# Split load of the constant table, bf16 operands for the expert-count matmuls, and a tidier wait rule in the one-hot builder

A Trainium2 kernel in raw Bass, reviewed for correctness before it was run.

## The reference

~~~python
import math
import jax, jax.numpy as jnp
from jax import lax
import numpy as np
D_MODEL = 1024
BATCH = 1
SEQ = 256
DEPTH = 1
DEC_BATCH = 8
DEC_SEQ = 1
PAST_LEN = 2048
PAGE_SIZE = 128
SSD_HEADS = 16
SSD_HEADDIM = 64
SSD_D = SSD_HEADS * SSD_HEADDIM
SSD_GROUPS = 2
D_STATE = 128
CONV_W = 4
CONV_DIM = SSD_D + 2 * SSD_GROUPS * D_STATE
SSD_CHUNK = 64
HG_HEADS = 8
HG_DK = 128
HG_DV = 128
HG_D = HG_HEADS * HG_DV
HG_CHUNK = 32
D_MIX = SSD_D + HG_D
IN_SPLITS = (SSD_D, CONV_DIM, SSD_HEADS, HG_HEADS * HG_DK, HG_HEADS * HG_DK, HG_D, HG_D)
IN_COLS = sum(IN_SPLITS)
N_EGROUPS = 4
EXPERTS_PER_GROUP = 4
N_EXPERTS = N_EGROUPS * EXPERTS_PER_GROUP
EXPERT_FF = 512
TOP_K = 2
PLE_DIM = 256
EPS = 1e-6
kernel_name = 'hybrid_ssd_hgrn2_hmoe_decode_step'
def _rms_unit(x):
    x32 = x.astype(jnp.float32)
    return x32 * lax.rsqrt(jnp.mean(x32 * x32, axis=-1, keepdims=True) + EPS)
def rmsnorm(x, w):
    return (_rms_unit(x) * w.astype(jnp.float32)).astype(x.dtype)
def causal_dwconv(x, buf, w, b):
    xp = jnp.concatenate([buf.astype(x.dtype), x], axis=1)
    out = lax.conv_general_dilated(
        xp, w[:, None, :].astype(x.dtype), window_strides=(1,), padding='VALID',
        dimension_numbers=('NWC', 'WIO', 'NWC'), feature_group_count=x.shape[-1])
    return out + b.astype(x.dtype), xp[:, -(CONV_W - 1):]
def _segsum(a):
    T = a.shape[-1]
    ar = jnp.broadcast_to(a[..., :, None], a.shape + (T,))
    ar = jnp.where(jnp.tril(jnp.ones((T, T), bool), -1), ar, 0.0)
    cs = jnp.cumsum(ar, axis=-2)
    return jnp.where(jnp.tril(jnp.ones((T, T), bool)), cs, -jnp.inf)
def _pad_seq(t, pad):
    return jnp.pad(t, [(0, 0), (0, pad)] + [(0, 0)] * (t.ndim - 2))
def ssd_chunked(x, dt, a_head, b_in, c_in, h0):
    bsz, L, H, P = x.shape
    Q = min(SSD_CHUNK, L)
    nc = -(-L // Q)
    pad = nc * Q - L
    rep = H // b_in.shape[2]
    bh = jnp.repeat(b_in, rep, axis=2)
    ch = jnp.repeat(c_in, rep, axis=2)
    N = bh.shape[-1]
    xdt = x * dt[..., None]
    a = dt * a_head
    xdt, a, bh, ch = (_pad_seq(t, pad) for t in (xdt, a, bh, ch))
    xdt = xdt.reshape(bsz, nc, Q, H, P)
    bh = bh.reshape(bsz, nc, Q, H, N)
    ch = ch.reshape(bsz, nc, Q, H, N)
    a = a.reshape(bsz, nc, Q, H).transpose(0, 3, 1, 2)
    a_cs = jnp.cumsum(a, axis=-1)
    lmat = jnp.exp(_segsum(a))
    y_diag = jnp.einsum('bclhn,bcshn,bhcls,bcshp->bclhp', ch, bh, lmat, xdt)
    decay_states = jnp.exp(a_cs[..., -1:] - a_cs)
    states = jnp.einsum('bclhn,bhcl,bclhp->bchpn', bh, decay_states, xdt)
    states = jnp.concatenate([h0[:, None], states], axis=1)
    chunk_a = jnp.pad(a_cs[..., -1], [(0, 0), (0, 0), (1, 0)])
    decay_chunk = jnp.exp(_segsum(chunk_a))
    new_states = jnp.einsum('bhzc,bchpn->bzhpn', decay_chunk, states)
    states_in, h_last = new_states[:, :-1], new_states[:, -1]
    y_off = jnp.einsum('bclhn,bchpn,bhcl->bclhp', ch, states_in, jnp.exp(a_cs))
    y = (y_diag + y_off).reshape(bsz, nc * Q, H, P)[:, :L]
    return y, h_last
def hgrn2_chunked(q, logf, k, v, s0):
    bsz, L, H, K = q.shape
    Q = min(HG_CHUNK, L)
    nc = -(-L // Q)
    pad = nc * Q - L
    q, logf, k, v = (_pad_seq(t, pad) for t in (q, logf, k, v))
    to_chunks = lambda t: t.reshape(bsz, nc, Q, H, t.shape[-1]).swapaxes(0, 1)
    causal = jnp.tril(jnp.ones((Q, Q), bool))[None, :, :, None, None]
    def step(s, inp):
        qc, gc, kc, vc = inp
        gcs = jnp.cumsum(gc, axis=1)
        o_inter = jnp.einsum('blhk,bhkv->blhv', qc * jnp.exp(gcs), s)
        diff = gcs[:, :, None] - gcs[:, None, :]
        decay = jnp.exp(jnp.where(causal, diff, -jnp.inf))
        attn = jnp.einsum('bihk,bjhk,bijhk->bhij', qc, kc, decay)
        o_intra = jnp.einsum('bhij,bjhv->bihv', attn, vc)
        g_last = gcs[:, -1]
        s_new = jnp.exp(g_last)[..., None] * s + jnp.einsum(
            'blhk,blhv->bhkv', kc * jnp.exp(g_last[:, None] - gcs), vc)
        return s_new, o_inter + o_intra
    s_last, o = lax.scan(step, s0, (to_chunks(q), to_chunks(logf), to_chunks(k), to_chunks(v)))
    o = o.swapaxes(0, 1).reshape(bsz, nc * Q, H, v.shape[-1])[:, :L]
    return o, s_last
def token_mixer(h, conv_buf, ssm0, hg0, lb, w_in, conv_w, conv_b, dt_bias, a_log, d_skip,
                ssd_norm_w, hg_norm_w, w_out):
    f32 = jnp.float32
    bsz, L, _ = h.shape
    offs = [int(o) for o in np.cumsum(IN_SPLITS)[:-1]]
    proj = h @ w_in
    z, xbc, dt_raw, q, f_raw, v, g = jnp.split(proj, offs, axis=-1)
    xbc, conv_new = causal_dwconv(xbc, conv_buf, conv_w, conv_b)
    xbc = jax.nn.silu(xbc)
    xs, b_in, c_in = jnp.split(xbc, [SSD_D, SSD_D + SSD_GROUPS * D_STATE], axis=-1)
    xs = xs.astype(f32).reshape(bsz, L, SSD_HEADS, SSD_HEADDIM)
    b_in = b_in.astype(f32).reshape(bsz, L, SSD_GROUPS, D_STATE)
    c_in = c_in.astype(f32).reshape(bsz, L, SSD_GROUPS, D_STATE)
    dt = jax.nn.softplus(dt_raw.astype(f32) + dt_bias.astype(f32))
    a_head = -jnp.exp(a_log.astype(f32))
    y, ssm_new = ssd_chunked(xs, dt, a_head, b_in, c_in, ssm0.astype(f32))
    y = y + d_skip.astype(f32)[:, None] * xs
    y = y.reshape(bsz, L, SSD_D) * jax.nn.silu(z.astype(f32))
    y = _rms_unit(y.reshape(bsz, L, SSD_GROUPS, SSD_D // SSD_GROUPS)).reshape(bsz, L, SSD_D)
    y = y * ssd_norm_w.astype(f32)
    f_raw = f_raw.astype(f32)
    fgate = lb + (1.0 - lb) * jax.nn.sigmoid(f_raw)
    kk = (1.0 - lb) * jax.nn.sigmoid(-f_raw)
    shp = (bsz, L, HG_HEADS, HG_DK)
    o, hg_new = hgrn2_chunked(q.astype(f32).reshape(shp), jnp.log(fgate).reshape(shp),
                              kk.reshape(shp), v.astype(f32).reshape(bsz, L, HG_HEADS, HG_DV),
                              hg0.astype(f32))
    o = _rms_unit(o).reshape(bsz, L, HG_D) * hg_norm_w.astype(f32) * jax.nn.silu(g.astype(f32))
    mixed = jnp.concatenate([y, o], axis=-1).astype(h.dtype)
    return mixed @ w_out, conv_new, ssm_new.astype(h.dtype), hg_new.astype(h.dtype)
def hier_moe(h, w_rg, b_rg, w_re, b_re, w_gate, w_up, w_down):
    f32 = jnp.float32
    bsz, L, D = h.shape
    t = h.reshape(bsz * L, D)
    glog = (t @ w_rg).astype(f32)
    gprob = jax.nn.softmax(glog, axis=-1)
    gsel = jnp.argmax(glog + b_rg.astype(f32), axis=-1)
    gw = jnp.take_along_axis(gprob, gsel[:, None], axis=-1)
    elog = (t @ w_re).astype(f32).reshape(-1, N_EGROUPS, EXPERTS_PER_GROUP)
    elog = jnp.take_along_axis(elog, gsel[:, None, None], axis=1)[:, 0]
    eprob = jax.nn.softmax(elog, axis=-1)
    _, topi = lax.top_k(elog + b_re.astype(f32)[gsel], TOP_K)
    ew = jnp.take_along_axis(eprob, topi, axis=-1)
    ew = ew / jnp.sum(ew, axis=-1, keepdims=True)
    eid = gsel[:, None] * EXPERTS_PER_GROUP + topi
    gates = jnp.sum(jax.nn.one_hot(eid, N_EXPERTS, dtype=f32) * (gw * ew)[..., None], axis=1)
    hg = jnp.einsum('nd,edf->nef', t, w_gate)
    hu = jnp.einsum('nd,edf->nef', t, w_up)
    act = jax.nn.silu(hg) * hu * gates[..., None].astype(t.dtype)
    return jnp.einsum('nef,efd->nd', act, w_down).reshape(bsz, L, D)
def trunk(x, p, ssm_in, conv_in, hg_in, W):
    f32 = jnp.float32
    lb_all = jnp.cumsum(jax.nn.softmax(W['lb_logits'].astype(f32), axis=0), axis=0)
    ssm_out, conv_out, hg_out = [], [], []
    for i in range(DEPTH):
        h = rmsnorm(x, W['norm_mix_w'][i])
        mix, conv_new, ssm_new, hg_new = token_mixer(
            h, conv_in[i], ssm_in[i], hg_in[i], lb_all[i], W['w_in'][i], W['conv_w'][i],
            W['conv_b'][i], W['dt_bias'][i], W['a_log'][i], W['d_skip'][i],
            W['ssd_norm_w'][i], W['hg_norm_w'][i], W['w_out'][i])
        x = x + mix
        x = x + hier_moe(rmsnorm(x, W['norm_ffn_w'][i]), W['w_router_group'][i],
                         W['b_router_group'][i], W['w_router_expert'][i],
                         W['b_router_expert'][i], W['w_exp_gate'][i], W['w_exp_up'][i],
                         W['w_exp_down'][i])
        gate = jax.nn.sigmoid((rmsnorm(x, W['norm_ple_w'][i]) @ W['w_ple_gate'][i]).astype(f32))
        x = x + (gate * (p[i] @ W['w_ple_proj'][i]).astype(f32)).astype(x.dtype)
        ssm_out.append(ssm_new)
        conv_out.append(conv_new)
        hg_out.append(hg_new)
    y = rmsnorm(x, W['final_norm_w'])
    return y, jnp.stack(ssm_out), jnp.stack(conv_out), jnp.stack(hg_out)
def setup_inputs(seed: int = 0) -> dict:
    key = jax.random.key(seed)
    ks = jax.random.split(key, 32)
    f32 = jnp.float32
    def nrm(k, shape, scale):
        return jax.random.normal(k, shape, f32) * scale
    dt0 = jnp.exp(jax.random.uniform(ks[10], (DEPTH, SSD_HEADS), f32,
                                     math.log(1e-3), math.log(1e-1)))
    return {
        'x_prompt': nrm(ks[0], (BATCH, SEQ, D_MODEL), 1.0),
        'x_sample': nrm(ks[1], (DEC_BATCH, DEC_SEQ, D_MODEL), 1.0),
        'state_ssm': nrm(ks[2], (DEPTH, DEC_BATCH, SSD_HEADS, SSD_HEADDIM, D_STATE), 0.5),
        'state_conv': nrm(ks[3], (DEPTH, DEC_BATCH, CONV_W - 1, CONV_DIM), 1.0),
        'state_hgrn': nrm(ks[4], (DEPTH, DEC_BATCH, HG_HEADS, HG_DK, HG_DV), 0.5),
        'p_prompt': nrm(ks[5], (DEPTH, BATCH, SEQ, PLE_DIM), 1.0),
        'p_sample': nrm(ks[6], (DEPTH, DEC_BATCH, DEC_SEQ, PLE_DIM), 1.0),
        'norm_mix_w': 1.0 + nrm(ks[7], (DEPTH, D_MODEL), 0.02),
        'w_in': nrm(ks[8], (DEPTH, D_MODEL, IN_COLS), D_MODEL ** -0.5),
        'conv_w': nrm(ks[9], (DEPTH, CONV_W, CONV_DIM), CONV_W ** -0.5),
        'conv_b': nrm(ks[11], (DEPTH, CONV_DIM), 0.02),
        'dt_bias': dt0 + jnp.log(-jnp.expm1(-dt0)),
        'a_log': jnp.log(jax.random.uniform(ks[12], (DEPTH, SSD_HEADS), f32, 1.0, 16.0)),
        'd_skip': 1.0 + nrm(ks[13], (DEPTH, SSD_HEADS), 0.1),
        'ssd_norm_w': 1.0 + nrm(ks[14], (DEPTH, SSD_D), 0.02),
        'lb_logits': nrm(ks[15], (DEPTH + 1, HG_HEADS * HG_DK), 0.1),
        'hg_norm_w': 1.0 + nrm(ks[16], (DEPTH, HG_D), 0.02),
        'w_out': nrm(ks[17], (DEPTH, D_MIX, D_MODEL), D_MIX ** -0.5),
        'norm_ffn_w': 1.0 + nrm(ks[18], (DEPTH, D_MODEL), 0.02),
        'w_router_group': nrm(ks[19], (DEPTH, D_MODEL, N_EGROUPS), D_MODEL ** -0.5),
        'b_router_group': nrm(ks[20], (DEPTH, N_EGROUPS), 0.01),
        'w_router_expert': nrm(ks[21], (DEPTH, D_MODEL, N_EXPERTS), D_MODEL ** -0.5),
        'b_router_expert': nrm(ks[22], (DEPTH, N_EGROUPS, EXPERTS_PER_GROUP), 0.01),
        'w_exp_gate': nrm(ks[23], (DEPTH, N_EXPERTS, D_MODEL, EXPERT_FF), D_MODEL ** -0.5),
        'w_exp_up': nrm(ks[24], (DEPTH, N_EXPERTS, D_MODEL, EXPERT_FF), D_MODEL ** -0.5),
        'w_exp_down': nrm(ks[25], (DEPTH, N_EXPERTS, EXPERT_FF, D_MODEL), EXPERT_FF ** -0.5),
        'norm_ple_w': 1.0 + nrm(ks[26], (DEPTH, D_MODEL), 0.02),
        'w_ple_gate': nrm(ks[27], (DEPTH, D_MODEL, D_MODEL), D_MODEL ** -0.5),
        'w_ple_proj': nrm(ks[28], (DEPTH, PLE_DIM, D_MODEL), PLE_DIM ** -0.5),
        'final_norm_w': 1.0 + nrm(ks[29], (D_MODEL,), 0.02),
    }
def reference(x_prompt, x_sample, state_ssm, state_conv, state_hgrn, p_prompt, p_sample,
              norm_mix_w, w_in, conv_w, conv_b, dt_bias, a_log, d_skip, ssd_norm_w, lb_logits,
              hg_norm_w, w_out, norm_ffn_w, w_router_group, b_router_group, w_router_expert,
              b_router_expert, w_exp_gate, w_exp_up, w_exp_down, norm_ple_w, w_ple_gate,
              w_ple_proj, final_norm_w):
    W = {
        'norm_mix_w': norm_mix_w, 'w_in': w_in, 'conv_w': conv_w, 'conv_b': conv_b,
        'dt_bias': dt_bias, 'a_log': a_log, 'd_skip': d_skip, 'ssd_norm_w': ssd_norm_w,
        'lb_logits': lb_logits, 'hg_norm_w': hg_norm_w, 'w_out': w_out,
        'norm_ffn_w': norm_ffn_w, 'w_router_group': w_router_group,
        'b_router_group': b_router_group, 'w_router_expert': w_router_expert,
        'b_router_expert': b_router_expert, 'w_exp_gate': w_exp_gate, 'w_exp_up': w_exp_up,
        'w_exp_down': w_exp_down, 'norm_ple_w': norm_ple_w, 'w_ple_gate': w_ple_gate,
        'w_ple_proj': w_ple_proj, 'final_norm_w': final_norm_w,
    }
    bp = x_prompt.shape[0]
    dtp = x_prompt.dtype
    ssm0 = jnp.zeros((DEPTH, bp, SSD_HEADS, SSD_HEADDIM, D_STATE), dtp)
    conv0 = jnp.zeros((DEPTH, bp, CONV_W - 1, CONV_DIM), dtp)
    hg0 = jnp.zeros((DEPTH, bp, HG_HEADS, HG_DK, HG_DV), dtp)
    y_prompt, ssm_p, conv_p, hg_p = trunk(x_prompt, p_prompt, ssm0, conv0, hg0, W)
    y_sample, ssm_s, conv_s, hg_s = trunk(x_sample, p_sample, state_ssm, state_conv,
                                          state_hgrn, W)
    return (y_prompt, y_sample, ssm_p, conv_p, hg_p, ssm_s, conv_s, hg_s)
_drawn_inputs = setup_inputs
def setup_inputs(seed=0):
    import zlib
    import numpy as np
    out = dict(_drawn_inputs(seed))
    spreads = {}
    factors = {'ssd_norm_w': 15.721,
     'hg_norm_w': 27.874,
     'b_router_group': 51.128,
     'b_router_expert': 27.794,
     'norm_ple_w': 200.0,
     'final_norm_w': 25.169,
     'norm_ffn_w': 8.0,
     'p_prompt': 3.196,
     'p_sample': 3.144,
     'w_ple_gate': 4.526,
     'w_ple_proj': 3.156}
    for name, (base, spread) in spreads.items():
        noise = np.random.default_rng([zlib.crc32(name.encode()), seed]).standard_normal(out[name].shape)
        drawn = base * np.exp(spread * noise) if base else spread * noise
        out[name] = __import__('jax').numpy.asarray(drawn.astype(out[name].dtype))
    for name, factor in factors.items():
        out[name] = (out[name] * factor).astype(out[name].dtype)
    return out
~~~

## The kernel before

This version passed the check below.

Parts that the change does not touch are left out, as marked.

~~~python
from contextlib import ExitStack
import concourse.bass as bass
import numpy as np
from concourse import mybir
ALU = mybir.AluOpType
ACT = mybir.ActivationFunctionType
AX = mybir.AxisListType
F32 = mybir.dt.float32
BF16 = mybir.dt.bfloat16
P = 128
D = 1024
NP_, NS = 256, 8
T = NP_ + NS
KT = D // P
H, HD, N = 16, 64, 128
G = 2
SD = H * HD
CONV = SD + 2 * G * N
CT = CONV // P
HH, DK, DV = 8, 128, 128
E, EG, EPG, FF = 16, 4, 4, 512
TOP_K = 2
FAR = 1e6
PLE = 256
EPS = 1e-6
ARENA = 43400
TOK = [(0, 128), (128, 128), (256, 8)]
BIG = 1e30
C_Z, C_X, C_DT, C_Q = 0, SD, SD + CONV, SD + CONV + H
P_X, P_Q, P_F, P_V, P_Z, P_G = 0, 12, 20, 28, 36, 44
NPROJ = 52
Y_NORM_AT = 6
LEVELS = 7
TAB0 = 2
OH_SLOTS = 8
RV = 8
K_ID, K_CAUSAL, K_ONES, K_AFTER, K_LM, K_W4 = 0, 128, 256, 512, 640, 640 + 1024
K_IOTA = K_W4 + 4
K_TOK = K_IOTA + 384
K_EPS = K_TOK + 3
K_N = K_EPS + 1
R_CW, R_CB, R_SN, R_HN, R_MIX, R_FFN, R_PLE, R_FIN, R_LB = 0, 48, 60, 68, 76, 84, 92, 100, 108
R_N = 124
def constants():
    i = np.arange(P)
    row, col = i[:, None], i[None, :]
    c = np.zeros((P, K_N), np.float32)
    c[:, K_ID:K_ID + P] = row == col
    c[:, K_CAUSAL:K_CAUSAL + P] = row <= col
    c[:, K_ONES:K_ONES + P] = 1.0
    c[:, K_ONES + P:K_ONES + 2 * P] = row <= col
    c[:, K_AFTER:K_AFTER + P] = row > col
    for a in range(LEVELS):
        x = row ^ col
# ... lines 55 to 61 left out
class JobList:
# ... lines 63 to 66 left out
    def __getitem__(self, name):
        return self.at[name if isinstance(name, tuple) else (name,)]
class ExpertSems:
    def __init__(self, sem, k):
# ... lines 71 to 79 left out
def make_jobs():
# ... lines 81 to 156 left out
    for tt in range(3):
        for half in range(2):
            (v if tt == 1 else a).add("out", tt, half)
    return a, v
def build(nc, ins, outs, consts):
    ja, jv = make_jobs()
    ds = bass.ds
    def dram(name, shape):
        return nc.dram_tensor(name, shape, F32, kind="Internal").ap()
# ... lines 166 to 174 left out
    with ctx:
        def sb(name, shape):
            return ctx.enter_context(nc.sbuf_tensor(name, shape, F32))
        def sem(name):
            return ctx.enter_context(nc.semaphore(name))
        K = sb("K", [P, K_N])
        ident = K[:, K_ID:K_ID + P]
        ones = K[:, K_ONES:K_ONES + P]
        eps = K[:, K_EPS:K_EPS + 1]
        xT = sb("xT", [P, KT, T])
# ... lines 185 to 189 left out
        used = [0]
        def carve(*shape, at=None):
            if at is not None:
                used[0] = at
            n = int(np.prod(shape))
# ... lines 195 to 202 left out
        PR = carve(NPROJ, T)
        W = carve(2, 4096)
        smalls = carve(900)
        early = used[0]
        CV = carve(CT, T)
# ... lines 208 to 214 left out
        EM = carve(4, 384)
# ... lines 216 to 227 left out
        AM = carve(2, H, P, at=P_Z * T)
# ... lines 229 to 232 left out
        QK = [carve(2, 8, NP_, at=decode)]
        R = carve(2, NP_)
        L = carve(2, NP_)
# ... lines 236 to 239 left out
        AT = carve(2, 384)
        klt = carve(2, 2, P)
        assert used[0] <= decode
        KL = [carve(2, NP_, at=KT * T), carve(2, NP_)]
        assert used[0] <= P_Q * T
        stage_h = carve(HH, DV, at=early)
        vb = carve(2, HH * DV)
        assert used[0] <= early + CT * T
        vss = stage_h[0:NS, :, :].rearrange("p a b -> p (a b)")
        KK = sq
        ysq, osq, ms = PR[:, P_Z:P_Z + 8], PR[:, P_V:P_V + 8], PR[:, P_Q:P_Q + 8]
        htok = carve(3, D, at=early)
        EW = [carve(3, 4096, at=slot0), carve(3, 4096, at=0)]
        xg = carve(2, D)
        xgT = carve(2, KT, P)
        sil = carve(2, FF)
        act = carve(2, FF)
        actT = carve(2, 4, P)
        ys = carve(2, D)
        assert used[0] <= early
        rv = carve(3 * E * RV // 2, at=slot0 + 12288).bitcast(BF16).rearrange("p (t e c) -> p t e c", t=3, c=RV)
        tabf = carve(3 * E, RV)
        Mt = carve(3, E)
        slot1 = carve(3, E)
        grest = carve(3, E)
        ple_in = carve(KT, T)
        OH = carve(OH_SLOTS * 3 * P // 2, at=used[0] - KT * T).bitcast(BF16).rearrange(
            "p (u t s) -> p u t s", u=OH_SLOTS, t=3)
        pairs = carve(3, 2, D, at=0)
        acc = carve(3, D)
        WP = carve(2, 4096, at=slot0)
        wpp = carve(2, D)
        ptok = carve(3, PLE)
        assert used[0] <= slot0 + 12288
        pT = carve(2, T, at=12288)
        gs = carve(2, T)
        ostage = carve(3, D)
        fT = carve(KT, T)
        sm = [0]
        def small(*shape):
            n = int(np.prod(shape))
            v = smalls[:, sm[0]:sm[0] + n]
            sm[0] += n
# ... lines 283 to 301 left out
        DX = small(NS, KT)
        EX = small(NS, KT)
        xds = small(NS, KT)
        yss = small(NS, KT)
        lbt = small(2, HH)
        lb = small(HH)
        oml = small(HH)
        lbe = small(3, HH)
        dpair = small(2)
        wr = sb("wr", [P, KT, 20])
        rb = sb("rb", [P, 20])
        rt = sb("rt", [P, 3, 20])
        rs = sb("rs", [P, 18, 3, 4])
        gates = sb("gates", [P, 3, E])
        r1 = sb("r1", [P, 8, 3])
        chips = sb("chips", [P, 2])
        rtok = sb("rtok", [P, 2, 3])
        row_of = ctx.enter_context(nc.sbuf_tensor("rows", [P, 2, 3 * E], mybir.dt.uint32))
        most = ctx.enter_context(nc.sbuf_tensor("most", [P, 1], mybir.dt.int32))
        dtx = sq[0:NS, 0:4, :].rearrange("p a b -> p (a b)")[:, 0:D]
        eax = sq[0:NS, 4:8, :].rearrange("p a b -> p (a b)")[:, 0:D]
        bank = [ctx.enter_context(nc.psum_tensor(f"bank{i}", [P, 512], F32)) for i in range(8)]
        a_full, a_took = sem("a_full"), sem("a_took")
        v_full, v_took = sem("v_full"), sem("v_took")
        ld_k = sem("ld_k")
        ld_x = [sem(f"ld_x{i}") for i in range(3)]
        tail_out, st_out = sem("tail_out"), sem("st_out")
        ld_p, ld_prm = sem("ld_p"), sem("ld_prm")
        ld_s = sem("ld_s")
        ld_r = sem("ld_r")
        w_slot = [sem("w_slot0"), sem("w_slot1")]
        sq_done, norm_done = sem("sq_done"), sem("norm_done")
        dve, o_dve = sem("dve"), sem("o_dve")
        ea_ready = sem("ea_ready")
        conv_done = sem("conv_done")
        silu_done = sem("silu_done")
        sp = sem("softplus")
        dt_ready = sem("dt_ready")
        am_ready = sem("am_ready")
        xw_ready = sem("xw_ready")
        dtx_ready = sem("dtx_ready")
        m_ready = sem("m_ready")
        bcs_out, bcb_in = sem("bcs_out"), [sem(f"bcb_in{i}") for i in range(4)]
        s1_in = [sem(f"s1_in{i}") for i in range(4)]
        s1_new, s1_out = sem("s1_new"), [sem(f"s1_out{i}") for i in range(4)]
# ... lines 347 to 355 left out
        vs_out, vb_in = sem("vs_out"), [sem("vb_in0"), sem("vb_in1")]
        s2_in = [sem("s2_in0"), sem("s2_in1")]
        s2_new, s2_out = sem("s2_new"), [sem("s2_out0"), sem("s2_out1")]
        u2_ready = sem("u2_ready")
        y_raw, gate_silu, sq_m, sd_m, mixed = (sem("y_raw"), sem("gate_silu"), sem("sq_m"), sem("sd_m"),
                                               sem("mixed"))
        r_in, r_exp = sem("r_in"), sem("r_exp")
        hrow_out = sem("hrow_out")
        mt_ready, oh_ready, oh_used, tab_ready = sem("mt_ready"), sem("oh_ready"), sem("oh_used"), sem("tab_ready")
        xg_clear = sem("xg_clear")
        pair_in, acc_ready = sem("pair_in"), sem("acc_ready")
        main, over = ExpertSems(sem, "m"), ExpertSems(sem, "o")
        o_tab, o_tab_took, o_oh_ready, o_oh_used = sem("o_tab"), sem("o_tab_took"), sem("o_oh_ready"), sem("o_oh_used")
        wp_again = sem("wp_again")
        ld_pg, ld_pp, x_new = sem("ld_pg"), sem("ld_pp"), sem("x_new")
        rtok_ready, gs_out = sem("rtok_ready"), sem("gs_out")
        o_store = sem("o_store")
        block = ctx.enter_context(nc.Block())
        @block.sync
        def _(eng):
            eng.dma_start(K[:, :], consts).then_inc(ld_k, 16)
            for i, (t0, n) in enumerate(TOK):
                src = ins["x_prompt"][0, t0:t0 + n] if i < 2 else ins["x_sample"][:, 0]
                eng.dma_start(xtok[0:n, i], src).then_inc(ld_x[i], 16)
            starts = ([C_X + 512 * g for g in range(3)] + [C_Q + 512 * g for g in range(6)] +
                      [C_Z + 512 * g for g in range(2)] + [C_Q + 3 * D + 512 * g for g in range(2)])
            eng.wait_ge(ld_prm, 16 * 9)
            for g, c in enumerate(starts):
                if g >= 2:
                    eng.wait_ge(a_full, ja["proj", 4 * g - 5] + 1)
                eng.dma_start(W[:, g % 2].rearrange("p (k c) -> p k c", k=KT), w_in[:, :, c:c + 512]
                              ).then_inc(w_slot[g % 2], 16)
            def w_out_group(g):
                if g < 2:
                    eng.wait_ge(a_full, ja["proj", 4 * (11 + g) + 3] + 1)
                else:
                    eng.wait_ge(v_full, jv["mix", 2 * (g - 2) + 1] + 1)
                eng.dma_start(W[:, (13 + g) % 2].rearrange("p (k c) -> p k c", k=16),
                              w_out[:, :, 256 * g:256 * g + 256]).then_inc(w_slot[(13 + g) % 2], 16)
            for g in range(2):
                w_out_group(g)
            def weights(m, t, ex, h, p, first):
                for k, (name, slot, full, used_by) in enumerate((
                        ("w_exp_gate", m.wg, m.g_full, t - 1), ("w_exp_up", m.wu, m.u_full, t - 1),
                        ("w_exp_down", m.wd, m.d_full, t * 2 - 2))):
                    if not first:
                        eng.wait_ge(full, used_by)
                    eng.dma_start(EW[p][:, k].rearrange("p (k c) -> p k c", k=KT if k < 2 else 4),
                                  ins[name][0, ds(ex, 1)].rearrange("e (k p) c -> p (e k) c", p=P)
                                  ).then_inc(slot[p], 16)
# ... lines 406 to 455 left out
            for tt, (t0, n) in enumerate(TOK):
                if tt == 1:
                    eng.wait_ge(v_took, jv["out", tt, 1] + 1)
                else:
                    eng.wait_ge(a_took, ja["out", tt, 1] + 1)
                dst = outs[0][0, t0:t0 + n] if tt < 2 else outs[1][:, 0]
                eng.dma_start(dst, ostage[0:n, tt]).then_inc(o_store, 16)
            eng.wait_ge(o_store, 48)
        @block.gpsimd
        def _(eng):
# ... lines 466 to 542 left out
            def gather(m, t, base):
# ... lines 544 to 546 left out
                eng.indirect_dma_start(
                    out=xg[:, p], out_offset=None, in_=h_rows,
                    in_offset=bass.IndirectOffsetOnAxis(ap=row_of[:, 0, base + t:base + t + 1], axis=0),
                    bounds_check=T - 1, oob_is_err=False).then_inc(m.rows[p], 16)
            def scatter(m, t, base):
                p = t % 2
                eng.wait_ge(m.d_took, 2 * (t + 1))
                eng.indirect_dma_start(
                    out=pair_rows, out_offset=bass.IndirectOffsetOnAxis(ap=row_of[:, 1, base + t:base + t + 1], axis=0),
                    in_=ys[:, p], in_offset=None,
                    bounds_check=TOP_K * T - 1, oob_is_err=False).then_inc(m.sent[p], 16)
            def tokens(m, n, base):
                for t in range(n + 4):
                    if base == 0 and t == TAB0:
                        eng.wait_ge(tab_ready, 2)
                    if t < n:
# ... lines 563 to 580 left out
        def _(eng):
            mm = nc.tensor.matmul
            def bank_a(n):
                if not isinstance(n, int) or n >= 4:
                    eng.wait_ge(a_took, n - 3)
            def open_a(*name):
# ... lines 587 to 594 left out
            def norm_part(k, c):
                ps = open_a("norm", k) if c == 0 else bank[ja["norm", k] % 4]
                eng.wait_ge(sq_done, k * KT + c + 1)
                last = mm(ps[:, 0:T], ones, sq[:, c], start=(c == 0), stop=(c == KT - 1))
                if c == KT - 1:
                    last.then_inc(a_full, 1)
            eng.wait_ge(ld_k, 16)
            for ft in range(KT):
                ps = open_a("xT", ft)
# ... lines 604 to 610 left out
            for ft in range(KT):
                norm_part(0, ft)
            def proj_tile(slot, j, first, n_bank, very_first=False):
                w = W[:, slot].rearrange("p (k c) -> p k c", k=KT)
                bank_a(first + j)
                ps = bank[(n_bank + j) % 4]
                for k in range(KT):
# ... lines 618 to 621 left out
            def proj_group(g):
                eng.wait_ge(w_slot[g % 2], 16 * (g // 2 + 1))
                for j in range(4):
                    n = ja["proj", 4 * g]
                    proj_tile(g % 2, j, n, n, g == 0 and j == 0)
            proj_group(0)
            eng.wait_ge(drow_ready, 1)
# ... lines 629 to 647 left out
            last.then_inc(v_full, 1)
            for g in range(G):
                ps = open_v("cb", g)
                mm(ps[:, 0:NP_], CV[:, KT + g, 0:P], CV[:, KT + G + g, 0:NP_], start=True, stop=True)
                mm(ps[:, NP_:384], CV[:, KT + g, P:NP_], CV[:, KT + G + g, P:NP_], start=True, stop=True
                   ).then_inc(v_full, 1)
            eng.wait_ge(dtx_ready, 2)
            ps = open_v("dts")
            for k, src in enumerate((dtx, eax)):
                for f in range(KT):
                    c = (k * KT + f) * NS
                    last = nc.tensor.transpose(ps[:, c:c + NS], src[:, f * P:(f + 1) * P], ident[0:NS, 0:NS])
            last.then_inc(v_full, 1)
            ps = open_a("btok")
            for tt in range(2):
                for g in range(G):
                    last = nc.tensor.transpose(ps[:, (2 * tt + g) * P:(2 * tt + g + 1) * P],
                                               CV[:, KT + g, tt * P:(tt + 1) * P], ident)
            last.then_inc(a_full, 1)
            ps = open_a("w")
            eng.wait_ge(dt_ready, 1)
            after = K[:, K_AFTER:K_AFTER + P]
            mm(ps[:, 0:H], after, av[:, 0], start=True, stop=False)
            mm(ps[:, 0:H], ones, av[:, 1], start=False, stop=True)
            mm(ps[:, H:2 * H], after, av[:, 1], start=True, stop=True).then_inc(a_full, 1)
            for i in range(3):
                ps = open_a("tail", i)
                for j in range(4):
                    last = nc.tensor.transpose(ps[0:11, j * P:(j + 1) * P], PR[:, 4 * i + j, NP_ - 3:T], ident)
                last.then_inc(a_full, 1)
            for tt in range(2):
                for half in range(2):
                    ps = open_v("xs", tt, half)
                    for j in range(4):
                        last = nc.tensor.transpose(ps[:, j * P:(j + 1) * P],
                                                   CV[:, 4 * half + j, tt * P:(tt + 1) * P], ident)
                    last.then_inc(v_full, 1)
            with eng.Fori(0, 2) as it:
                for g in range(2):
                    n = ja["proj", 16 + 4 * g]
                    eng.wait_ge(w_slot[g], it * 16 + 48)
# ... lines 689 to 691 left out
            def diff(h):
                ps = open_a("diff", h)
                eng.wait_ge(am_ready, 2)
                causal = K[:, K_CAUSAL:K_CAUSAL + P]
                mm(ps[:, 0:NP_], AM[:, 0, h], K[:, K_CAUSAL:K_CAUSAL + NP_], start=True, stop=False, skip_group_check=True)
                mm(ps[:, P:NP_], av[:, 1, h:h + 1].to_broadcast([P, P]), causal, start=False, stop=True,
                   skip_group_check=True)
                mm(ps[:, NP_:384], AM[:, 1, h], causal, start=True, stop=True, skip_group_check=True).then_inc(a_full, 1)
            def y_head(h):
                ps = bank[4 + jv["y", h // 2] % 4] if h % 2 else open_v("y", h // 2)
                eng.wait_ge(m_ready, h + 1)
                r = slice(HD * (h % 2), HD * (h % 2) + HD)
# ... lines 704 to 735 left out
            def levels(h):
                qk, hl = QK[h // 2 % 2], h % 2
                eng.wait_ge(qk_ready, 16 * (h // 2 + 1))
                for tt in range(2):
                    tk = slice(tt * P, (tt + 1) * P)
                    for b in range(2):
                        ps = open_v("lv", h, tt, b)
                        for j in range(4):
                            a = 4 * b + j
                            if a < LEVELS:
                                x = y = qk[:, hl, a, tk]
                            else:
                                x, y = KK[:, h, tk], PR[:, P_Q + h, tk]
                            last = mm(ps[:, j * P:(j + 1) * P], x, y, start=True, stop=True)
# ... lines 750 to 777 left out
            for h in range(HH):
# ... lines 779 to 781 left out
                if h == Y_NORM_AT:
                    for g in range(G):
                        ps = open_a("yn", g)
                        eng.wait_ge(sq_m, 1)
                        for j in range(4):
                            last = mm(ps[:, 0:T], ones, ysq[:, 4 * g + j], start=(j == 0), stop=(j == 3))
                        last.then_inc(a_full, 1)
                g = 9 + h // 2
                if h % 2 == 0:
                    eng.wait_ge(w_slot[g % 2], 16 * (g // 2 + 1))
                for j in range(2):
                    if j and h:
                        head_out(h - 1)
                    jw = 2 * (h % 2) + j
# ... lines 796 to 799 left out
            def mix(c, ks):
# ... lines 801 to 809 left out
                for k in ks:
                    if c == 0 and k >= KT:
                        eng.wait_ge(mixed, k + 1)
                    x = PR[:, k] if k < KT else PR[:, P_F + k - KT]
                    last = mm(ps[:, 0:T], w[:, k, (c % 2) * P:(c % 2) * P + P], x, start=(k == 0), stop=(k == 15))
                if 15 in ks:
# ... lines 816 to 818 left out
            for h in range(HH):
                ps = open_a("on", h)
                eng.wait_ge(sq_m, 2 + h // 4)
                mm(ps[:, 0:T], ones, osq[:, h], start=True, stop=True).then_inc(a_full, 1)
            for c in range(2, 4):
                mix(c, range(KT))
            for c in range(4):
                mix(c, range(KT, 16))
            def router_part(k):
                ps = open_v("rlog") if k == 0 else bank[4 + jv["rlog"] % 4]
                eng.wait_ge(norm_done, KT + k + 1)
                last = mm(ps[0:20, 0:T], wr[:, k], hT[:, k], start=(k == 0), stop=(k == KT - 1))
# ... lines 831 to 837 left out
            for c in range(4, KT):
                mix(c, range(16))
                norm_part(1, c - 4)
                if c >= 6:
                    for k in ((0, 1, 2, 3) if c == 6 else (4, 5)):
                        router_part(k)
            for c in range(4, KT):
# ... lines 845 to 849 left out
                ps = open_a("ht", i, half)
                for j in range(4):
                    last = nc.tensor.transpose(ps[0:n, j * P:(j + 1) * P], hT[:, 4 * half + j, t0:t0 + n], ident)
                last.then_inc(a_full, 1)
            for half in range(2):
                h_row(0, half)
            ps = open_v("rt")
            eng.wait_ge(v_took, jv["rlog"] + 1)
            for i, (t0, n) in enumerate(TOK):
                nc.tensor.transpose(ps[0:n, 20 * i:20 * i + 20], rstd[0:20, 0, t0:t0 + n], ident[0:20, 0:20])
            eng.wait_ge(a_took, ja["norm", 1] + 1)
            turn_factors(ps, 60).then_inc(v_full, 1)
            for i in range(1, 3):
                for half in range(2):
                    h_row(i, half)
            eng.wait_ge(mt_ready, 3)
            ps = open_v("cnt")
            for i in range(4):
                c = slice(E * i, E * i + E)
                for k in range(min(i + 1, 3)):
                    last = mm(ps[:, c], ones if k < i else K[:, K_CAUSAL:K_CAUSAL + P], Mt[:, k],
                              start=(k == 0), stop=(k == min(i, 2)))
            last.then_inc(v_full, 1)
            def table(ps, first, turns, ready, used_, done):
                for t in range(first, turns):
                    eng.wait_ge(ready, t + 1)
                    for i in range(3):
                        last = mm(ps[:, RV * (t - first):RV * (t - first + 1)], OH[:, t % OH_SLOTS, i], rv[:, i, t % E], start=(i == 0), stop=(i == 2))
                    last.then_inc(used_ if t < turns - 1 else done, 1)
            table(open_v("tab", 0), 0, TAB0, oh_ready, oh_used, v_full)
            table(open_v("tab", 1), TAB0, E, oh_ready, oh_used, v_full)
            def gate(m, t, h, p, wait=True):
                wg = EW[p][:, 0].rearrange("p (k c) -> p k c", k=KT)
                eng.wait_ge(m.x_took, t * 2 + 2)
                if wait:
                    eng.wait_ge(m.t_took, t - 1)
                eng.wait_ge(m.wg[p], h * 16 + 16)
                for k in range(KT):
                    last = mm(bank[p][:, :], xgT[:, p, k], wg[:, k], start=(k == 0), stop=(k == KT - 1))
                last.then_inc(m.g_full, 1)
            def turn_rows(m, t, h, p):
# ... lines 891 to 1016 left out
        def _(eng):
            activation = nc.scalar.activation
            def full(*name):
                n = ja[name]
                eng.wait_ge(a_full, n + 1)
                return bank[n % 4]
            for r, name, rows in ((R_CW, "conv_w", 48), (R_CB, "conv_b", 12), (R_SN, "ssd_norm_w", 8),
                                  (R_HN, "hg_norm_w", 8), (R_MIX, "norm_mix_w", 8), (R_FFN, "norm_ffn_w", 8),
                                  (R_PLE, "norm_ple_w", 8)):
                src = ins[name][0]
                src = (src.rearrange("k (c p) -> (k c) p", p=P) if name == "conv_w"
                       else src.rearrange("(c p) -> c p", p=P))
                eng.dma_start(prow[r:r + rows], src).then_inc(ld_prm, 16)
            eng.dma_start(prow[R_FIN:R_FIN + 8], ins["final_norm_w"].rearrange("(c p) -> c p", p=P)).then_inc(ld_prm, 16)
            eng.dma_start(prow[R_LB:R_LB + 16], ins["lb_logits"].rearrange("r (c p) -> (r c) p", p=P)).then_inc(ld_prm, 16)
            def root(k):
                activation(rstd[:, 1], full("norm", k)[:, 0:T], ACT.Sqrt, scale=1.0 / D, bias=eps).then_inc(a_took, 1)
            def square(c, sem_, count):
                eng.wait_ge(sem_, count)
                activation(sq[:, c], xT[:, c], ACT.Square).then_inc(sq_done, 1)
            eng.wait_ge(ld_k, 16)
            for ft in range(KT):
                ps = full("xT", ft)[:, 0:T]
                activation(sq[:, ft], ps, ACT.Square).then_inc(sq_done, 1)
                activation(xT[:, ft], ps, ACT.Copy).then_inc(a_took, 1)
            root(0)
            eng.wait_ge(lb_in, 2)
            activation(lbt, lbt, ACT.Exp).then_inc(lb_exp, 1)
            eng.wait_ge(ld_s, 48)
            activation(aneg, alog, ACT.Exp).then_inc(lb_exp, 1)
            def proj(n, func=ACT.Copy):
                activation(PR[:, n], full("proj", n)[:, 0:T], func).then_inc(a_took, 1)
            def conv_silu(c):
                eng.wait_ge(conv_done, c + 1)
                activation(CV[:, c], CV[:, c], ACT.Silu).then_inc(silu_done, 1)
            for n in range(CT):
                proj(n)
                if n >= 2:
                    conv_silu(n - 2)
            for c in (CT - 2, CT - 1):
                conv_silu(c)
# ... lines 1058 to 1074 left out
            for n in range(P_Q + 4, P_V + 4):
                if P_F <= n < P_V:
                    f_gates(n - P_F)
                else:
                    proj(n)
                b = n - (P_Q + 5)
                if not 0 <= b < NS:
                    continue
                if b == 0:
# ... lines 1084 to 1225 left out
        def _(eng):
# ... lines 1227 to 1237 left out
            def tt(out, a, b, op=ALU.mult):
                return nc.vector.tensor_tensor(out, a, b, op)
            def ts(out, a, s1, op0, s2=None, op1=None):
                if op1 is None:
                    return nc.vector.tensor_scalar(out, a, s1, None, op0)
                return nc.vector.tensor_scalar(out, a, s1, s2, op0, op1)
            def stt(out, a, s, b, op0, op1):
# ... lines 1245 to 1293 left out
            link(tt(dtr[:, 0:2], ps[:, 0:2 * H].rearrange("p (t h) -> p t h", h=H),
                    dtb.rearrange("p (o h) -> p o h", o=1).to_broadcast([P, 2, H]), ALU.add))
            tt(dtr[0:NS, 2], ps[0:NS, 2 * H:3 * H], dtb[0:NS], ALU.add).then_inc(v_took, 1)
            took("dt")
            link(ts(dt2, dtr, -1.0, ALU.mult))
            tt(dt1, dt2, dtr, ALU.max).then_inc(sp, 1)
            eng.wait_ge(sp, 2)
            ts(dt3, dt2, 1.0, ALU.add).then_inc(sp, 1)
            eng.wait_ge(sp, 4)
            link(ts(dt1, dt3, 1.0, ALU.is_equal))
            link(ts(dt3, dt3, -1.0, ALU.add))
            link(tt(dt3, dt3, dt1, ALU.add))
            link(tt(dt4, dt4, dt1, ALU.add))
            link(nc.vector.reciprocal(dtv, dt3))
            link(tt(dt4, dt4, dt2))
            link(tt(dt4, dt4, dtv))
            link(stt(dtv, dtr, 0.0, dt4, ALU.max, ALU.add))
            stt(av, dtv, -1.0, aneg.rearrange("p (o h) -> p o h", o=1).to_broadcast([P, 3, H]),
                ALU.mult, ALU.mult).then_inc(dt_ready, 1)
            eng.wait_ge(dt_ready, 1)
            nc.vector.tensor_copy(dtx.rearrange("p (h q) -> p h q", q=HD), spread(dtv[0:NS, 2], HD)).then_inc(dtx_ready, 1)
            eng.wait_ge(ea_ready, 1)
            nc.vector.tensor_copy(eax.rearrange("p (h q) -> p h q", q=HD), spread(ea[0:NS], HD)).then_inc(dtx_ready, 1)
            after = K[:, K_AFTER:K_AFTER + P].rearrange("p (o s) -> p o s", o=1).to_broadcast([P, H, P])
            nc.vector.tensor_copy(bcs, full("bcs")[0:NS, :]).then_inc(v_took, 1)
            for g in range(G):
                tt(CBm[:, g], full("cb", g)[:, 0:384], K[:, K_CAUSAL:K_CAUSAL + 384]).then_inc(v_took, 1)
            ps = full("dts")
            link(nc.vector.tensor_copy(DX, ps[:, 0:64].rearrange("p (f b) -> p b f", f=KT)))
            nc.vector.tensor_copy(EX, ps[:, 64:128].rearrange("p (f b) -> p b f", f=KT)).then_inc(v_took, 1)
            took("dts")
            tt(xds, CV[:, 0:KT, NP_:T].rearrange("p f b -> p b f"), DX).then_inc(xds_ready, 1)
            for i in range(2):
                for half in range(2):
                    tt(xdt[:, i, 512 * half:512 * half + 512].rearrange("p (h q) -> p h q", q=HD),
                       full("xs", i, half)[:, :].rearrange("p (h q) -> p h q", q=HD),
                       spread(dtv[:, i, 8 * half:8 * half + 8], HD)).then_inc(v_took, 1)
            for i in range(2):
                tt(AM[:, i], after, spread(av[:, i], P)).then_inc(am_ready, 1)
            took("xs", 1, 1)
            eng.wait_ge(a_took, ja["w"] + 1)
# ... lines 1335 to 1365 left out
            def last_of(x, s):
                return x[:, :, :, s - 1:s].to_broadcast([P, 2, NP_ // (2 * s), s])
            def tree(pair, first=0, stop=8):
                h = slice(2 * pair, 2 * pair + 2)
                f2 = PR[:, P_F + 2 * pair:P_F + 2 * pair + 2, 0:NP_]
                q2 = PR[:, P_Q + 2 * pair:P_Q + 2 * pair + 2, 0:NP_]
                k2 = KK[:, h, 0:NP_]
                qk = QK[pair % 2]
                if pair >= 2 and first == 0:
                    eng.wait_ge(v_full, jv["off", 2 * pair - 3] + 1)
                if first == 0:
                    nc.vector.tensor_copy(R, f2)
                    link(nc.vector.memset(L, 1.0))
                for a in range(first, stop):
                    s = 2 ** a
                    ql, qr = halves(q2, s)
# ... lines 1382 to 1410 left out
            for h in range(H):
                eng.wait_ge(a_took, ja["diff", h] + 1)
                tt(EM[:, h % 4], EM[:, h % 4], CBm[:, h // 8]).then_inc(m_ready, 1)
                if h % 2 and h >= 3:
                    y_take(h // 2 - 1)
            y_take(KT - 1)
# ... lines 1417 to 1419 left out
            def mask(h, i, b):
                r = 2 * h + i - 1
                if b == 0 and r > 0:
                    eng.wait_ge(at_ready, r)
                tt(LVt[:, i, 4 * b:4 * b + 4].rearrange("p a b -> p (a b)"), full("lv", h, i, b)[:, :],
# ... lines 1425 to 1468 left out
                    eng.wait_ge(sd_m, 2 + h // 4)
                tt(o[:, h], o[:, h], ms[:, h]).then_inc(mixed, 1)
            for c in range(KT):
                tt(xT[:, c], xT[:, c], full("mix", c)[:, 0:T], ALU.add).then_inc(v_took, 1)
                if c:
                    weighted(c - 1, "mix", R_FFN)
            weighted(KT - 1, "mix", R_FFN)
            def bc(x, n=4):
                return x.rearrange("p (t o) -> p t o", o=1).to_broadcast([P, 3, n])
            def red(out, x, op):
                link(nc.vector.tensor_reduce(out, x, AX.X, op))
            def first_max(out, x, tmp, m):
                red(m, x, ALU.max)
                link(tt(tmp, x, bc(m), ALU.is_equal))
                link(tt(tmp, tmp, w4))
                red(m, tmp, ALU.max)
                link(tt(out, tmp, bc(m), ALU.is_equal))
            w4 = K[:, K_W4:K_W4 + 4].rearrange("p (o e) -> p o e", o=1).to_broadcast([P, 3, 4])
            link(nc.vector.memset(rt[:, :, :], 0.0))
            eng.wait_ge(mixers_done, 1)
            for i in range(3):
                link(nc.vector.memset(Mt[:, i], 0.0))
            nc.vector.tensor_copy(rstd[0:20, 0], full("rlog")[0:20, 0:T]).then_inc(v_took, 1)
            ps = full("rt")
            token_factors(0, ps[:, 60:63]).then_inc(rtok_ready, 1)
            eng.wait_ge(rtok_ready, 2)
            tt(rt[:, 0:2], ps[:, 0:40].rearrange("p (t c) -> p t c", c=20), spread(rtok[:, 0, 0:2], 20))
            ts(rt[0:NS, 2], ps[0:NS, 40:60], rtok[0:NS, 0, 2:3], ALU.mult).then_inc(v_took, 1)
            took("rt")
            lg = rt[:, :, 0:4]
            red(r1[:, 0], lg, ALU.max)
            tt(rs[:, 0], lg, bc(r1[:, 0]), ALU.subtract).then_inc(r_in, 1)
            link(tt(rs[:, 3], lg, rb[:, 0:4].rearrange("p (o e) -> p o e", o=1).to_broadcast([P, 3, 4]), ALU.add))
            ohg = rs[:, 5]
            first_max(ohg, rs[:, 3], rs[:, 4], r1[:, 3])
            g4 = gates[:, :, :].rearrange("p t (g e) -> p t g e", g=EG)
            ohb = ohg.rearrange("p t (g o) -> p t g o", o=1).to_broadcast([P, 3, EG, EPG])
            link(tt(g4, rt[:, :, 4:20].rearrange("p t (g e) -> p t g e", g=EG), ohb))
            red(rs[:, 7], g4.rearrange("p t g e -> p t e g"), ALU.add)
            link(tt(g4, rb[:, 4:20].rearrange("p (o g e) -> p o g e", o=1, g=EG).to_broadcast([P, 3, EG, EPG]), ohb))
            red(rs[:, 14], g4.rearrange("p t g e -> p t e g"), ALU.add)
# ... lines 1510 to 1517 left out
            for i, (t0, n) in enumerate(TOK):
                tt(Mt[0:n, i].rearrange("p (g e) -> p g e", g=EG), ohb[0:n, i], chosen[0:n, i]).then_inc(mt_ready, 1)
            eng.wait_ge(r_exp, 1)
            red(r1[:, 1], rs[:, 1], ALU.add)
# ... lines 1522 to 1532 left out
            link(tt(r1[:, 2], r1[:, 2], r1[:, 5]))
            link(tt(rs[:, 10], rs[:, 10], bc(r1[:, 2])))
            link(tt(g4, ohb, rs[:, 10].rearrange("p t (o e) -> p t o e", o=1).to_broadcast([P, 3, EG, EPG])))
            tokid = K[:, K_TOK:K_TOK + 3]
            nc.vector.tensor_copy(rv[:, :, :, 0], K[:, K_TOK:K_TOK + 1].rearrange("p (o c) -> p o c", o=1)
                                  .to_broadcast([P, 3, E]))
            for i, (t0, n) in enumerate(TOK):
                nc.vector.memset(rv[:, i, :, 1], float(t0))
            nc.vector.memset(rv[:, :, :, 6:RV], 1.0)
            ts(rv[:, :, :, 2].rearrange("p t (g e) -> p t g e", g=EG),
               rs[:, 15].rearrange("p t (o e) -> p t o e", o=1).to_broadcast([P, 3, EG, EPG]), float(T), ALU.mult)
            link(nc.vector.tensor_copy(rv[:, :, :, 3], gates[:, :, :]))
            link(tt(grest[:, :, :], gates[:, :, :], rv[:, :, :, 3], ALU.subtract))
            link(nc.vector.tensor_copy(rv[:, :, :, 4], grest[:, :, :]))
            link(tt(rv[:, :, :, 5], grest[:, :, :], rv[:, :, :, 4], ALU.subtract))
            ps = full("cnt")
            eng.wait_ge(mt_ready, 3)
            tt(slot1[:, :, :], ps[:, 0:3 * E].rearrange("p (t e) -> p t e", e=E), Mt[:, :, :])
            nc.vector.tensor_reduce(most[:, :], ps[:, 3 * E:4 * E], AX.X, ALU.max).then_inc(v_took, 1)
            took("cnt")
            def one_hots(start, turns, first, ready, used_, uncounted=OH_SLOTS + 99):
                for t in range(start, turns):
                    c = (first + t) // E
                    before = t - OH_SLOTS
                    if before >= 0 and before != uncounted:
                        eng.wait_ge(used_, before + (1 if before < uncounted else 0))
                    tt(OH[:, t % OH_SLOTS], K[:, K_IOTA + P * c:K_IOTA + P * c + P].rearrange("p (o s) -> p o s", o=1)
                       .to_broadcast([P, 3, P]),
                       slot1[:, :, t % E:t % E + 1].to_broadcast([P, 3, P]), ALU.is_equal).then_inc(ready, 1)
            def tables(ps, turns, first):
                return nc.vector.tensor_copy(tabf[:, first:first + turns].rearrange("p t c -> p (t c)"),
                                             ps[:, 0:RV * turns])
            def row_numbers(turns, first, chain):
                f = tabf[:, first:first + turns]
                tt(f[:, :, 3], f[:, :, 3], f[:, :, 4], ALU.add)
                tt(f[:, :, 0], f[:, :, 0], f[:, :, 1], ALU.add)
                link(ts(f[:, :, 6], f[:, :, 6], -FAR, ALU.mult, FAR, ALU.add), chain)
                link(tt(f[:, :, 0], f[:, :, 0], f[:, :, 6], ALU.add), chain)
                nc.vector.tensor_copy(row_of[:, 0, first:first + turns], f[:, :, 0])
                link(tt(f[:, :, 3], f[:, :, 3], f[:, :, 5], ALU.add), chain)
                return tt(row_of[:, 1, first:first + turns], f[:, :, 0], f[:, :, 2], ALU.add)
            one_hots(0, TAB0 + 1, 0, oh_ready, oh_used)
            tables(full("tab", 0), TAB0, 0).then_inc(v_took, 1)
            took("tab", 0)
            row_numbers(TAB0, 0, dve).then_inc(tab_ready, 1)
            one_hots(TAB0 + 1, E, 0, oh_ready, oh_used, TAB0 - 1)
            tables(full("tab", 1), E - TAB0, TAB0).then_inc(v_took, 1)
            took("tab", 1)
# ... lines 1581 to 1587 left out
            def result(m, t, h, p, wait=True):
                for half in range(2):
                    eng.wait_ge(m.d_full, t * 2 + (1 + half))
                    if wait and not half:
                        eng.wait_ge(m.sent[p], h * 16)
                    nc.vector.tensor_copy(ys[:, p, 512 * half:512 * half + 512], bank[6 + half][:, :]).then_inc(m.d_took, 1)
# ... lines 1594 to 1610 left out
            with eng.If(crowded > P):
                one_hots(0, 2 * E, E, o_oh_ready, o_oh_used)
                eng.wait_ge(o_tab, 1)
                link(tables(bank[4], 2 * E, E), o_dve)
# ... lines 1615 to 1647 left out
_INS = ["x_prompt", "x_sample", "state_ssm", "state_conv", "state_hgrn", "p_prompt", "p_sample", "norm_mix_w",
# ... lines 1649 to 1651 left out
_OUTS = [(1, NP_, D), (NS, 1, D), (1, 1, H, HD, N), (1, 1, 3, CONV), (1, 1, HH, DK, DV),
         (1, NS, H, HD, N), (1, NS, 3, CONV), (1, NS, HH, DK, DV)]
def kernel(**inputs):
# ... lines 1655 to 1658 left out
    for name in _INS:
        x = np.ascontiguousarray(inputs[name])
        arrays[f"in_{name}"] = x
        ins[name] = nc.dram_tensor(f"in_{name}", x.shape, mybir.dt.from_np(x.dtype), kind="ExternalInput").ap()
    arrays["constants"] = constants()
    consts = nc.dram_tensor("constants", (P, K_N), F32, kind="ExternalInput").ap()
    outs = [nc.dram_tensor(f"out_{i}", shape, F32, kind="ExternalOutput").ap() for i, shape in enumerate(_OUTS)]
    build(nc, ins, outs, consts)
    r = run_bass_kernel_spmd(nc, [arrays], core_ids=[0])
    return tuple(r.results[0][f"out_{i}"] for i in range(len(_OUTS)))
~~~

## The change

The constant table is loaded in two DMAs, so that the transposes and the first norm sums can start once the identity, causal and ones columns are in SBUF, while the masks, iota and epsilon follow behind the token loads under their own semaphore. The per-expert counting matmuls run in bf16: `Mt` is stored as bf16, and a bf16 copy `counters` of the causal and ones blocks replaces the fp32 stationary operands. Every value involved is 0 or 1, so the counts stay exact in fp32 PSUM. The default of `uncounted` in `one_hots` becomes `None` in place of a large sentinel.

~~~diff
--- before.py
+++ after.py
@@ -258,9 +258,10 @@
         ys = carve(2, D)
         assert used[0] <= early
         rv = carve(3 * E * RV // 2, at=slot0 + 12288).bitcast(BF16).rearrange("p (t e c) -> p t e c", t=3, c=RV)
         tabf = carve(3 * E, RV)
-        Mt = carve(3, E)
+        Mt = carve(3 * E // 2).bitcast(BF16).rearrange("p (t e) -> p t e", t=3)
+        counters = carve(P).bitcast(BF16)
         slot1 = carve(3, E)
         grest = carve(3, E)
         ple_in = carve(KT, T)
         OH = carve(OH_SLOTS * 3 * P // 2, at=used[0] - KT * T).bitcast(BF16).rearrange(
@@ -322,9 +323,9 @@
         eax = sq[0:NS, 4:8, :].rearrange("p a b -> p (a b)")[:, 0:D]
         bank = [ctx.enter_context(nc.psum_tensor(f"bank{i}", [P, 512], F32)) for i in range(8)]
         a_full, a_took = sem("a_full"), sem("a_took")
         v_full, v_took = sem("v_full"), sem("v_took")
-        ld_k = sem("ld_k")
+        ld_k, ld_masks = sem("ld_k"), sem("ld_masks")
         ld_x = [sem(f"ld_x{i}") for i in range(3)]
         tail_out, st_out = sem("tail_out"), sem("st_out")
         ld_p, ld_prm = sem("ld_p"), sem("ld_prm")
         ld_s = sem("ld_s")
@@ -372,12 +373,13 @@
         o_store = sem("o_store")
         block = ctx.enter_context(nc.Block())
         @block.sync
         def _(eng):
-            eng.dma_start(K[:, :], consts).then_inc(ld_k, 16)
+            eng.dma_start(K[:, 0:K_AFTER], consts[:, 0:K_AFTER]).then_inc(ld_k, 16)
             for i, (t0, n) in enumerate(TOK):
                 src = ins["x_prompt"][0, t0:t0 + n] if i < 2 else ins["x_sample"][:, 0]
                 eng.dma_start(xtok[0:n, i], src).then_inc(ld_x[i], 16)
+            eng.dma_start(K[:, K_AFTER:K_N], consts[:, K_AFTER:K_N]).then_inc(ld_masks, 16)
             starts = ([C_X + 512 * g for g in range(3)] + [C_Q + 512 * g for g in range(6)] +
                       [C_Z + 512 * g for g in range(2)] + [C_Q + 3 * D + 512 * g for g in range(2)])
             eng.wait_ge(ld_prm, 16 * 9)
             for g, c in enumerate(starts):
@@ -664,8 +666,9 @@
                     last = nc.tensor.transpose(ps[:, (2 * tt + g) * P:(2 * tt + g + 1) * P],
                                                CV[:, KT + g, tt * P:(tt + 1) * P], ident)
             last.then_inc(a_full, 1)
             ps = open_a("w")
+            eng.wait_ge(ld_masks, 16)
             eng.wait_ge(dt_ready, 1)
             after = K[:, K_AFTER:K_AFTER + P]
             mm(ps[:, 0:H], after, av[:, 0], start=True, stop=False)
             mm(ps[:, 0:H], ones, av[:, 1], start=False, stop=True)
@@ -866,9 +869,9 @@
             ps = open_v("cnt")
             for i in range(4):
                 c = slice(E * i, E * i + E)
                 for k in range(min(i + 1, 3)):
-                    last = mm(ps[:, c], ones if k < i else K[:, K_CAUSAL:K_CAUSAL + P], Mt[:, k],
+                    last = mm(ps[:, c], counters[:, P:2 * P] if k < i else counters[:, 0:P], Mt[:, k],
                               start=(k == 0), stop=(k == min(i, 2)))
             last.then_inc(v_full, 1)
             def table(ps, first, turns, ready, used_, done):
                 for t in range(first, turns):
@@ -1033,9 +1036,9 @@
                 activation(rstd[:, 1], full("norm", k)[:, 0:T], ACT.Sqrt, scale=1.0 / D, bias=eps).then_inc(a_took, 1)
             def square(c, sem_, count):
                 eng.wait_ge(sem_, count)
                 activation(sq[:, c], xT[:, c], ACT.Square).then_inc(sq_done, 1)
-            eng.wait_ge(ld_k, 16)
+            eng.wait_ge(ld_masks, 16)
             for ft in range(KT):
                 ps = full("xT", ft)[:, 0:T]
                 activation(sq[:, ft], ps, ACT.Square).then_inc(sq_done, 1)
                 activation(xT[:, ft], ps, ACT.Copy).then_inc(a_took, 1)
@@ -1310,8 +1313,9 @@
             link(stt(dtv, dtr, 0.0, dt4, ALU.max, ALU.add))
             stt(av, dtv, -1.0, aneg.rearrange("p (o h) -> p o h", o=1).to_broadcast([P, 3, H]),
                 ALU.mult, ALU.mult).then_inc(dt_ready, 1)
             eng.wait_ge(dt_ready, 1)
+            eng.wait_ge(ld_masks, 16)
             nc.vector.tensor_copy(dtx.rearrange("p (h q) -> p h q", q=HD), spread(dtv[0:NS, 2], HD)).then_inc(dtx_ready, 1)
             eng.wait_ge(ea_ready, 1)
             nc.vector.tensor_copy(eax.rearrange("p (h q) -> p h q", q=HD), spread(ea[0:NS], HD)).then_inc(dtx_ready, 1)
             after = K[:, K_AFTER:K_AFTER + P].rearrange("p (o s) -> p o s", o=1).to_broadcast([P, H, P])
@@ -1485,8 +1489,9 @@
                 link(tt(out, tmp, bc(m), ALU.is_equal))
             w4 = K[:, K_W4:K_W4 + 4].rearrange("p (o e) -> p o e", o=1).to_broadcast([P, 3, 4])
             link(nc.vector.memset(rt[:, :, :], 0.0))
             eng.wait_ge(mixers_done, 1)
+            nc.vector.tensor_copy(counters, K[:, K_CAUSAL:K_CAUSAL + 2 * P])
             for i in range(3):
                 link(nc.vector.memset(Mt[:, i], 0.0))
             nc.vector.tensor_copy(rstd[0:20, 0], full("rlog")[0:20, 0:T]).then_inc(v_took, 1)
             ps = full("rt")
@@ -1549,14 +1554,15 @@
             eng.wait_ge(mt_ready, 3)
             tt(slot1[:, :, :], ps[:, 0:3 * E].rearrange("p (t e) -> p t e", e=E), Mt[:, :, :])
             nc.vector.tensor_reduce(most[:, :], ps[:, 3 * E:4 * E], AX.X, ALU.max).then_inc(v_took, 1)
             took("cnt")
-            def one_hots(start, turns, first, ready, used_, uncounted=OH_SLOTS + 99):
+            def one_hots(start, turns, first, ready, used_, uncounted=None):
                 for t in range(start, turns):
                     c = (first + t) // E
                     before = t - OH_SLOTS
                     if before >= 0 and before != uncounted:
-                        eng.wait_ge(used_, before + (1 if before < uncounted else 0))
+                        skipped = uncounted is not None and before > uncounted
+                        eng.wait_ge(used_, before + 1 - skipped)
                     tt(OH[:, t % OH_SLOTS], K[:, K_IOTA + P * c:K_IOTA + P * c + P].rearrange("p (o s) -> p o s", o=1)
                        .to_broadcast([P, 3, P]),
                        slot1[:, :, t % E:t % E + 1].to_broadcast([P, 3, P]), ALU.is_equal).then_inc(ready, 1)
             def tables(ps, turns, first):
~~~

## The check

The check is the build for the chip, then a run in the instruction-level simulator with its race detector on. The run must end, and the outputs must be finite and agree with the reference within bounds. The ways it can end:

A. it passes
B. a data race: two accesses to the same memory (SBUF, PSUM or DRAM) that nothing orders, a PSUM bank conflict among them
C. a semaphore race: a wait that different increments can meet, or an increment or clear that is not ordered with a wait and can change what the wait sees
D. deadlock or hang: instructions wait on each other for ever, whether the build finds the cycle, the simulator stops, or the run times out
E. NaN or inf turns up in an output or on the way
F. wrong values: finite, but they differ from the reference by more than the check allows
G. a read of memory that was never written or still holds another tile's data, or an access out of bounds
H. the build refuses the kernel: no space, an operand or instruction that the hardware rules do not allow, or a check of the builder such as low-precision accumulation
I. the chip stops the program with an error

## The review, before the run

**Split load of K.** The first DMA writes columns 0 to 511: identity, causal, ones, and the second causal block. The second writes 512 to 2055: after, level masks, w4, iota, token ids and eps. The ranges are disjoint and cover the whole table. Each semaphore gets exactly one increment of 16, and every wait on it is for 16.

Readers, engine by engine:
- PE: the early transposes and norm sums use only `ident` and `ones`, behind `eng.wait_ge(ld_k, 16)`. The first visible use of a later column is `after` in "w", now behind `eng.wait_ge(ld_masks, 16)`. `diff` reads only K columns 128 to 383, causal and ones.
- ScalarE: `root` reads `eps` (column 2055), and the engine now waits on `ld_masks` before any ACTIVATE. If it reads a first-part column, `full("xT", ft)` orders that read through PE's `ld_k` wait.
- VectorE: `after`, w4, iota and token ids all come after its new `ld_masks` wait. Its causal reads follow `full("cb", g)`, which PE signals after waiting on `ld_k`.
- GpSimd: no use of K is visible, but part of its stream is left out.

No deadlock: the second DMA is issued before `eng.wait_ge(ld_prm, 16 * 9)`, with no wait in front of it.

**counters.** VectorE writes it once, after `mixers_done`, with no increment of its own. PE reads it after `eng.wait_ge(mt_ready, 3)`. Those three increments come from later VectorE instructions, with linked `Mt` memsets in between. The passing version already relies on this order: the memsets into `rv` carry no increment, and PE reads `rv` after a later `oh_ready`. The copy is also complete: 256 bf16 elements from K columns 128 to 383, so no unwritten element is read.

**Layout and numbers.** `counters[:, 0:P]` is causal and `counters[:, P:2 * P]` is ones, matching the old choice for `k == i` and `k < i`. Both matmul operands are bf16. Entries are 0 or 1 and sums are at most 264 in fp32 PSUM, so the counts are exact. The start and stop flags are unchanged.

`slot1` multiplies fp32 PSUM by bf16 `Mt`. The same mix of input types exists in `tt(grest, gates, rv[:, :, :, 3], ...)`. Writing `Mt` as bf16 by memset and `tt` has a precedent in `rv`.

**Arena.** `Mt` shrinks from 48 to 24 words and `counters` adds 128, a net +104. Relative to `slot0`, `Mt` is at 12864–12888, `counters` 12888–13016, `slot1` 13016–13064, `grest` 13064–13112, and `ple_in` 13112–15224. OH still starts where `ple_in` starts and needs 1536 of its 2112 words, so that alias is unchanged.

The words `counters` takes formerly held `slot1`, `grest` and 8 words of OH, all written after the same `mixers_done` wait. Writing them a little earlier, but still after that wait, needs no new order unless `mixers_done` leaves out a mixer buffer. The old `rv`, `Mt` and OH writes argue against that.

The end moves from `slot0 + 15120` to `slot0 + 15224`. With ARENA 43400 this fits if `slot0` is at most 28176. The definition of `slot0` is not shown. If PR starts the arena, `early` is 13728 + 8192 + 900 = 22820, `htok` ends at 25892 and CV at 25988. A `slot0` just past either leaves about 2190 words or more. **This is the place that deserves the least trust**, as an overflow would be refused at build.

**one_hots.** With `None`, `skipped` is False and the wait is `before + 1`, as before, since 107 was never reached. With `uncounted = 1`, `before = 0` waits for 1, 1 is skipped, and 2 waits for 2, the same as the old rule. PE's increments on `oh_used` are unchanged. The subtraction of a bool gives an int.

**Semaphore count.** One more is added. The visible list is well below the 256 that the Trainium skill gives per NeuronCore in its overview page.

Chances: A 89%, B 3%, C 1%, D 1%, E 0.5%, F 1%, G 1.5%, H 2.5%, I 0.5%.
Forecast: A

## The result

The version passed the check.

## Which parts matter

Each of these was run through the same check:

- the change without its part at lines 380 to 668 (from `starts = ([C_X + 512 * g for g in range(3)] + [C_Q + 512 * g for g in `) of the kernel before: deadlocked ("DeadlockException: Deadlock detected! / simulate(): machine quiescent with 32 timeline(s) still parked — deadlock: /   core 0 I-296: parked on SemWait { wait: SyncWait { sync_type: semaphore, id: 103, ant_name: Some("v_took"), wait_mode: sem_ge_imm, wait_value: Some(5), wait_reg: None }, receive_overhead_ns: 8 }")
- the change without its part at lines 870 to 1037 (from `last = mm(ps[:, c], ones if k < i else K[:, K_CAUSAL:K_CAUSAL + P], Mt`) of the kernel before: was refused by the build ("AssertionError: matmul: lhsT has dtype dt.float32 and rhs dt.bfloat16; when either input is float32 or float32r both must have the same dtype (the compiler back end fails NEFF generation with NCC_IBIR034 "Mixing of 32-bit and non-32-bit Matmult inputs not supported"); tensor_copy one operand into a tile of the other's dtype /   line 1672, in kernel: build(nc, ins, outs, consts) /   line 582, in build: @block.tensor")

## Why

**The two halves of K.** The first DMA fills columns 0 to 511 and raises `ld_k`. The second fills 512 to 2055 and raises `ld_masks`. Each semaphore has one increment of 16 and every printed wait is for 16, so no partial count can satisfy a wait.

The early PE work, as far as it is shown, reads only `ident` and `ones`, below column 384. `root` reads `eps` at column 2055, and ScalarE passes `eng.wait_ge(ld_masks, 16)` before any ACTIVATE. PE and VectorE each have the same wait in front of `after`. On VectorE it also precedes w4, iota and the token ids.

Had the second DMA raised `ld_k` instead, two transfers in flight would have shared one count. The Trainium skill's page on DMA bandwidth and descriptors warns that a wait can then pass before the first transfer has fully landed. That slip was not run.

**The increment behind the new waits.** The run without lines 380 to 668 drops the second DMA and PE's new wait, while the ScalarE and VectorE waits stay. Nothing then raises `ld_masks`. In code order, ScalarE's wait stands before its first printed `a_took` increment, and VectorE's stands after `dt_ready`.

ScalarE therefore parks at its wait. PE needs `a_took` to reuse a bank through `eng.wait_ge(a_took, n - 3)`, so it stops behind ScalarE, and work that depends on either stops too. The printed wait, `v_took` for 5, is one of the 32 parked timelines. It reads as a consequence, because the only semaphore that the removed part touches is `ld_masks`. The tool text does not name the engine.

**dtypes of the counting matmul.** The run without lines 870 to 1037 puts back fp32 `ones` and causal against bf16 `Mt`. The build refused it with "lhsT has dtype dt.float32 and rhs dt.bfloat16". Narrowing `Mt` therefore forces the stationary operand out of fp32 too, which `counters` does. The counts stay exact because all entries are 0 or 1 and sums reach at most 264 in fp32 PSUM.

**counters.** Its `tensor_copy` carries no increment. PE reads it after `eng.wait_ge(mt_ready, 3)`, and those increments come from much later VectorE instructions in the same queue. The race detector accepted this. The copy takes 256 columns from `K_CAUSAL`, so causal lands in `[0:P]` and ones in `[P:2 * P]`. Swapping the two slices in the matmul would have given wrong ranks and totals (not run).

**Arena.** `Mt` loses 24 words and `counters` adds 128. OH still starts where `ple_in` starts and uses 1536 of its 2112 words. The accepted build shows that the shifted layout fits, and the race detector found no unordered reuse in it.

**one_hots.** With `uncounted=1`, `before` of 0 waits for 1, 1 is skipped and 2 waits for 2. With `None` the wait is `before + 1`. Both match the old rule.

**Not settled.** The second run stopped at the build, so it does not show whether ScalarE's move from `ld_k` to `ld_masks` is needed. No run removes only the PE or only the VectorE wait. Either may already be implied by the dt chain if that chain passes through ScalarE work. The spare room in the arena is not shown.

## On a chip

The pass leaves open whether the un-incremented `counters` copy has always landed when PE reads it on silicon. The Trainium skill's VectorE page reports stale same-engine reads between adjacent unsynchronised instructions, gone with one intervening instruction; here many intervene, but the reader is PE, a case that page does not measure. No chip run or timing is shown.

## The review in hindsight

The forecast was right. The deciding step was listing the readers of K by column and engine and finding the late columns it listed behind `ld_masks`, together with the note that the second DMA is issued before any wait on its queue. The run without that DMA confirms how much hangs on it. The check "Both matmul operands are bf16" also matches the build's refusal when only one is.

There is one small flaw in the review. It says the words of `counters` formerly held `slot1`, `grest` and 8 words of OH. Those come to 104, and the other 24 are the tail of the old fp32 `Mt`; the conclusion stands, since `Mt` too was written after `mixers_done`.

The stated intent says the first norm sums can start before the masks land. `norm_part` waits on `sq_done`, which ScalarE raises only after its `ld_masks` wait, so of the two only the early transposes gain, and those only until one needs a bank back through `a_took`. The review did not remark on this. It affects speed, not correctness.

The arena was named as least trustworthy because the definition of `slot0` is left out; the build settled that.

## What to carry to other kernels

When one load is split in two and some reader waits for one part alone, give each part its own semaphore. List every reader by the columns it uses, and check that the new load is not queued behind anything that depends on it: here, dropping the second DMA left waits that nothing could meet. When one matmul operand is narrowed to bf16, change the other with it, since the build refuses fp32 against bf16. A parked wait printed in a deadlock report may be far from its cause, so look for the semaphore that lost its increment.
